# A change to a kernel

A Trainium2 kernel in raw Bass. Each change is traced through the code before it is run; then its result is given, and at the end why.

## The inputs

From the reference program:

~~~python
D_MODEL = 2048
BATCH = 1
SEQ = 512
DEPTH = 1
CHUNK = 64
N_PREV_CHUNKS = 8
BAND = N_PREV_CHUNKS + 1
REL_CLIP = 128
A_HEADS = 8
A_HEAD_DIM = 128
A_WIDTH = A_HEADS * A_HEAD_DIM
LRU_WIDTH = 512
LRU_BLOCKS = 8
LRU_BLOCK_DIM = LRU_WIDTH // LRU_BLOCKS
CONV_WIDTH = 4
LRU_C = 8.0
N_MEM = 256
C_HEADS = 4
C_HEAD_DIM = 128
C_WIDTH = C_HEADS * C_HEAD_DIM
MIX_WIDTH = A_WIDTH + LRU_WIDTH + C_WIDTH
IN_WIDTH = 3 * A_WIDTH + 2 * LRU_WIDTH + C_WIDTH
N_BRANCHES = 3
PEER_HEADS = 8
N_KEYS = 128
N_EXPERTS = N_KEYS * N_KEYS
PEER_QDIM = 256
PEER_HALF = PEER_QDIM // 2
PEER_TOPK = 16
TOK_BLOCK = 128
EPS = 1e-6
NEG = -1e30
kernel_name = "hybrid_chunk_attn_rglru_memxattn_peer"
~~~

The reference program's inputs, by name, type and shape:

~~~text
x: float32 [1, 512, 2048]
mem: float32 [1, 256, 2048]
norm1_g: float32 [2048]
w_in: float32 [2048, 4608]
attn_q_norm_g: float32 [128]
attn_k_norm_g: float32 [128]
rel_bias: float32 [8, 257]
conv_w: float32 [4, 512]
conv_b: float32 [512]
lru_wa: float32 [8, 64, 64]
lru_ba: float32 [512]
lru_wx: float32 [8, 64, 64]
lru_bx: float32 [512]
lru_lambda: float32 [512]
mem_norm_g: float32 [2048]
w_mem_kv: float32 [2048, 1024]
xq_norm_g: float32 [128]
xk_norm_g: float32 [128]
w_gate: float32 [2048, 6144]
b_gate: float32 [6144]
w_branch: float32 [2048, 2048]
w_o: float32 [2048, 2048]
norm2_g: float32 [2048]
w_peer_q: float32 [2048, 2048]
peer_keys: float32 [8, 2, 128, 128]
peer_u: float32 [16384, 2048]
peer_v: float32 [16384, 2048]
~~~

## The kernel

This version passes the check below. Parts that the changes do not touch are left out, as marked.

~~~python
from contextlib import ExitStack
import concourse.bass as bass
import numpy as np
from concourse import mybir
F32 = mybir.dt.float32
U32 = mybir.dt.uint32
F32R = mybir.dt.float32r
ALU = mybir.AluOpType
ACT = mybir.ActivationFunctionType
AX_X = mybir.AxisListType.X
P = 128
D = 2048
KC = D // P
S = 512
TT = S // P
MEM = 256
MT = MEM // P
CHUNK = 64
HA = 8
HC = 4
DH = 128
LC = 4
TAPS = 4
# ... lines 24 to 31 left out
NX = 16
# ... lines 33 to 42 left out
EPS = 1e-6
# ... lines 44 to 46 left out
SLOTS = 4
# ... lines 48 to 59 left out
S_QC = T_QC - T_LRU
# ... lines 61 to 71 left out
W_PIECES, G_PIECES = 6, 4
# ... lines 73 to 77 left out
N_FIRST = sum(FIRST_ROWS)
N_DOT, N_ADD = 2 * JG + len(MORE_DOT), 2 * JG + len(MORE_ADD)
N_LOOP = 5
G_TURN, T_LAST, N_TURN = 6, 5, 10
# ... lines 82 to 90 left out
    before, behind, n = [[] for _ in range(NH)], [[] for _ in range(NH)], 2
# ... lines 92 to 101 left out
def parts_split(n, half=1):
    return n + 1 if isinstance(n, int) and n < R_V else 2 * n - R_V + half + 1
class Steps:
    def __init__(self, eng, sem):
        self.eng, self.sem, self.start, self.n, self.turn, self.per = eng, sem, 0, 0, None, 0
    def loop(self, turn, per, first=0):
# ... lines 108 to 111 left out
    def did(self, ins):
        ins.then_inc(self.sem, 1)
        self.n += 1
        return self.n
    def wait(self, n=None):
        n = self.start + (self.n if n is None else n)
        self.eng.wait_ge(self.sem, n if self.turn is None else self.turn * self.per + n)
def hybrid_block(nc, x_t, mem_t, g1, g2, gmem, head_g, w_memk, w_memv, w_qk, w_lru_in, w_v, rel_rev,
                 lru_w, lru_vec, w_mix, b_gate, w_o, w_pq, keys, w_exp, u_rows, v_rows, out_t):
    ctx = ExitStack()
    with ctx:
        def sb(name, shape, dt=F32):
            return ctx.enter_context(nc.sbuf_tensor(name, shape, dt))
        def sem(name):
            return ctx.enter_context(nc.semaphore(name))
        ones = sb("ones", [P, P])
        ident = sb("ident", [P, P])
        iota = sb("iota", [P, P])
        vecs = sb("vecs", [P, 3 * KC])
        hgain = sb("hgain", [P, 4])
        bgate = sb("bgate", [P, 3 * KC])
# ... lines 133 to 138 stand in the diff
        ssum = sb("ssum", [P, 2, TT])
        rinv = sb("rinv", [P, 2, TT])
        QM, KV, QC, GL, XL = 0, 4096, 12288, 14336, 16384
        MK, MV, TZ, Z = 18448, 19472, 20496, 22544
# ... lines 143 to 147 left out
        ring = [place(f"ring{i}", 64 + 8 * i, [16, P]) for i in range(SLOTS)]
# ... lines 149 to 156 left out
        w_hi = [place(f"w_hi{i}", 80 + 16 * i, [16, P], F32R) for i in range(2)]
        w_lo = [place(f"w_lo{i}", 88 + 16 * i, [16, P], F32R) for i in range(2)]
# ... lines 159 to 201 left out
        xsq = at(KV, KC, S)
        msq = at(QC, KC, MEM)
# ... lines 204 to 208 left out
        xl = at(XL, LC, S + TAPS - 1)
        mk = at(MK, HC, MEM)
        mv = at(MV, MT, HC * DH)
        rt = [at(Z + 1024 * i, S) for i in range(2)]
        sq = [at(Z + 1024 * i + 512, S) for i in range(2)]
        lw = at(TZ, 2, LC, P)
# ... lines 215 to 219 left out
        fill_sq = [place(f"fill_sq{i}", 199.0625 + 2 * i, [S]) for i in range(2)]
# ... lines 221 to 232 left out
        rtx = at(Z + 2048, S)
        sumsq = at(Z, S)
        sqx = at(Z + 512, S)
        rt2 = at(Z + 1024, S)
        h2 = [at(Z + 1536 + 512 * i, S) for i in range(2)]
# ... lines 238 to 255 left out
        bank = [ctx.enter_context(nc.psum_tensor(f"bank{i}", [P, S], F32)) for i in range(8)]
# ... lines 257 to 259 left out
        fill_ps = [bank[3][:, :], bank[7][:, :]]
# ... lines 261 to 267 left out
        const_made = sem("const_made")
        mem_sq, x_sq = sem("mem_sq"), sem("x_sq")
        mem_acc, x_acc = sem("mem_acc"), sem("x_acc")
        norm_ss = sem("norm_ss")
        norm_rt = sem("norm_rt")
        mem_h, h_ready = sem("mem_h"), sem("h_ready")
# ... lines 274 to 277 left out
        branch_high, branch_ready = sem("branch_high"), sem("branch_ready")
        x_back, m_hi_ok, m_ready = sem("x_back"), sem("m_hi_ok"), sem("m_ready")
# ... lines 280 to 287 stand in the diff
        rel_in, rel_filled, rel_out, bias_in, bias_ok = (
            sem("rel_in"), sem("rel_filled"), sem("rel_out"), sem("bias_in"), sem("bias_ok"))
# ... lines 290 to 303 left out
        qc_sq, qc_ss, qc_rt, qc_ok = sem("qc_sq"), sem("qc_ss"), sem("qc_rt"), sem("qc_ok")
# ... lines 305 to 307 left out
        h2_ready = sem("h2_ready")
        h2_made, h2_hi = sem("h2_made"), sem("h2_hi")
# ... lines 310 to 315 stand in the diff
            sem("g_shift"), sem("g_exp"), sem("route_ok"), sem("route_tr"), sem("route_copied"))
        ident_ok, tok_mm, tok_copied = sem("ident_ok"), sem("tok_mm"), sem("tok_copied")
# ... lines 318 to 342 left out
        def _(sync):
            def load(tile, src):
                if tile >= SLOTS:
                    sync.wait_ge(tile_done, tile - SLOTS + 1)
                slot = ring[tile % SLOTS][:, :, :].rearrange("p a b -> p (a b)")
# ... lines 348 to 354 left out
                sync.dma_start(xT[:, 4 * q:4 * q + 4, :], x_t[:, 4 * q:4 * q + 4, :]).then_inc(x_in[q], 16)
            for k in range(1, HC):
# ... lines 357 to 362 stand in the diff
                sync.wait_ge(tile_done, T_MV + k + 1)
                load_half(k, w_lru_in[k])
            def load_pairs(w, split, first, turns):
                with sync.Fori(0, turns) as t:
                    for k in range(2):
                        sync.wait_ge(quarter_lo, 8 * t + 4 * (split + k + 1))
                        load_half(k, row(w, 2 * t + first + k))
# ... lines 370 to 382 left out
            def load_raw(m, src):
                sync.wait_ge(split_lo, m - 1)
                sync.dma_start(ring[m_slot][:, :, :].rearrange("p a b -> p (a b)"), src).then_inc(raw_in[m_slot], 16)
            for m_slot in range(2):
                sync.wait_ge(quarter_lo, 4 * (S_WO + KC - 1 + m_slot))
                sync.dma_start(ring[m_slot][:, :, :].rearrange("p a b -> p (a b)"), w_pq[m_slot]).then_inc(raw_in[m_slot], 16)
            def load_tile(n, src, slot, number=None):
                sync.wait_ge(split_lo, n - 1 if number is None else number)
                sync.dma_start(ring[slot][:, :, :].rearrange("p a b -> p (a b)"), src).then_inc(raw_in[slot], 16)
# ... lines 392 to 448 left out
            def load_gelus(g, a, pieces=range(G_PIECES)):
                tiles = JG // G_PIECES
                for p in pieces:
                    sync.dma_start(act_in[a][:, tiles * p:tiles * (p + 1), 0:ND],
                                   gel_dram[bass.ds(JG * g + tiles * p, tiles)].rearrange("j p n -> p j n")).then_inc(act_raw[a], 16)
# ... lines 454 to 503 left out
        def _(pool):
            nc.gpsimd.memset(ident[:, :], 0.0).then_inc(pool_step, 1)
            pool.iota(iota[:, :], [[1, P]], base=0, channel_multiplier=0,
                      allow_small_or_imprecise_dtypes=True).then_inc(const_made, 1)
# ... lines 508 to 515 stand in the diff
                    pool.wait_ge(quarter_hi, 4 * number + q + 1)
                    nc.gpsimd.tensor_tensor(p_lo[:, part, :], ring[slot][:, part, :], p_hi[:, part, :].bitcast(F32),
                                            ALU.subtract).then_inc(quarter_lo, 1)
# ... lines 519 to 528 left out
            def v_stage(h):
                if h < HA:
                    nc.gpsimd.tensor_copy(vs[h % 2], vA[:, :, h * DH:(h + 1) * DH]).then_inc(at_a.staged_v, 1)
                else:
                    j = h - HA
                    nc.gpsimd.tensor_copy(vs[h % 2][:, 0:MT, :], mv[:, :, j * DH:(j + 1) * DH]).then_inc(at_c.staged_v, 1)
            def fill_low(i):
                number, q = S_QC + 1 + i // 4, i % 4
                part = slice(4 * q, 4 * q + 4)
                pool.wait_ge(quarter_hi, 4 * number + q + 1)
                nc.gpsimd.tensor_tensor(p_lo[:, part, :], ring[number % 2][:, part, :], p_hi[:, part, :].bitcast(F32),
                                        ALU.subtract).then_inc(quarter_lo, 1)
# ... lines 541 to 547 left out
            pool.wait_ge(v_copied, MT + 2 * TT)
# ... lines 549 to 576 left out
            nc.gpsimd.memset(sumsq, 0.0).then_inc(x2_sum, 1)
            def add_square(c):
# ... lines 579 to 583 left out
                nc.gpsimd.tensor_tensor(sumsq, sumsq, sqx, ALU.add).then_inc(x2_sum, 1)
# ... lines 585 to 588 left out
            low_part(1, S_WO + KC - 1)
            add_square(KC - 2)
            def low(n, b):
# ... lines 592 to 597 stand in the diff
                for b in range(2):
                    low(2 * t + b, b)
            low(R_DVE - 1, (R_DVE - 1) % 2)
            pool.wait_ge(x_ready, 2)
            for k in range(NS):
                part, of = slice(NX * k, NX * k + NX), slice(NX * k, NX * k + NX)
                pool.dma_start(x_idx[part, :], x_of[P - NX:, of]).then_inc(x_put, 16)
                pool.dma_start(x_w[part, :], x_wof[P - NX:, of]).then_inc(x_put, 16)
            def column(index, i, b):
                nc.gpsimd.tensor_copy(g_col[b][:, :], index[:, bass.ds(i, 1), :].rearrange("p a h -> p (a h)")).then_inc(gath_col, 1)
            def gather(first, rows, index, t, following=None):
                for b in range(4):
                    pool.wait_ge(gath_col, 4 * t + b + 1 + first)
                    for half in range(2):
                        to = 2 * (b % 2) + half
                        pool.wait_ge(gath_free, 8 * t + 2 * b + half + 1 + 2 * first)
# ... lines 614 to 642 left out
        def _(act_e):
            def f(out, in_, func=ACT.Copy, **kw):
                return nc.scalar.activation(out, in_, func, **kw)
            for dst, src in ((vecs[:, 0:KC], g1), (vecs[:, KC:2 * KC], g2), (vecs[:, 2 * KC:], gmem),
# ... lines 647 to 663 stand in the diff
            def head_root(n, width, number):
                act_e.wait_ge(head_ss, number)
                f(rt[n % 2][:, 0:width], bank[4 + n % 2][:, 0:width], ACT.Sqrt, scale=1.0 / DH,
                  bias=eps[:, 0:1]).then_inc(head_rt, 1)
            for k in range(HC):
                act_e.wait_ge(tile_done, T_MK + k + 1)
                f(mk[:, k, :], bank[k][:, 0:MEM]).then_inc(acc_copied, 1)
                if k >= 2:
                    act_e.wait_ge(head_ss, k - 1)
                f(sq[k % 2][:, 0:MEM], bank[k][:, 0:MEM], ACT.Square).then_inc(head_sq, 1)
                if k >= 2:
                    act_e.wait_ge(head_ok, k - 1)
                if k == 0:
# ... lines 677 to 683 stand in the diff
                            rext[:, :].unsqueeze(1).to_broadcast([HA, P, EXT])).then_inc(rel_out, 16)
            for c in range(KC):
                act_e.wait_ge(h_made, c + 1)
                f(norm_hi[:, c, :], hT[:, c, :]).then_inc(h_high, 1)
            def high_part(slot, number, tiles, used, quarters=range(4)):
                act_e.wait_ge(pair_in[slot], 16 * tiles)
                for q in quarters:
                    if q < 3:
                        act_e.wait_ge(part_used, 3 * number + q - 2)
                    else:
                        act_e.wait_ge(tile_done, used)
                    part = slice(4 * q, 4 * q + 4)
                    f(p_hi[:, part, :], ring[slot][:, part, :]).then_inc(quarter_hi, 1)
            act_e.wait_ge(tile_done, T_MV + 3)
            act_e.wait_ge(pair_in[0], 16)
            for q in range(4):
                f(p_hi[:, 4 * q:4 * q + 4, :], ring[0][:, 4 * q:4 * q + 4, :]).then_inc(quarter_hi, 1)
            act_e.wait_ge(tile_done, T_MV + 4)
            for m in range(MT):
                f(mv[:, m, :], bank[2 + m][:, :]).then_inc(v_copied, 1)
            high_part(1, 1, 1, T_LRU + 1)
            act_e.wait_ge(vec_in, 16 * 6)
            act_e.wait_ge(lam_abs, 1)
# ... lines 707 to 713 stand in the diff
                two_ahead(T_LRU + k)
            act_e.wait_ge(h_ready, KC)
            def gate_pair(p):
                side = p // 2
                for k in (2 * (p % 2), 2 * (p % 2) + 1):
                    act_e.wait_ge(lru_mm, LC * side + k + 1)
                    if side and k == 0:
                        act_e.wait_ge(conv_ok, LC)
                    f((rg, ig)[side][:, k, :], bank[6 + k % 2][:, :], ACT.Sigmoid, bias=lvec[:, 5 + side, k:k + 1]
                      ).then_inc(lru_sig, 1)
                if side == 0:
                    act_e.wait_ge(sp_ok, 1)
                    for k in (2 * p, 2 * p + 1):
                        act_e.wait_ge(lru_sig, k + 1)
                        f(rg[:, k, :], rg[:, k, :], ACT.Tanh, scale=sp[:, 5, k:k + 1]).then_inc(lru_tanh, 1)
            for t in range(N_QK // 4):
                for k in range(4):
                    act_e.wait_ge(tile_done, 4 * t + T_QK + k + 1)
                    f(head_place(t, k), bank[k][:, :]).then_inc(acc_copied, 1)
                    act_e.wait_ge(head_ss, 4 * t + k + HC - 1)
                    f(sq[k % 2], bank[k][:, :], ACT.Square).then_inc(head_sq, 1)
# ... lines 735 to 740 left out
                    if t == 2:
                        act_e.wait_ge(lru_m2, k + 1)
                        f(rg[:, k, :], rg[:, k, :], ACT.Sqrt).then_inc(lru_mult, 1)
# ... lines 744 to 767 left out
            def copies(h):
# ... lines 769 to 776 left out
                else:
                    for kt in range(MT):
                        act_e.wait_ge(at_c.turned, MT * (h - HA) + (MT if kt else 1))
                        f(pTc[kt], bank[4 + kt][:, :]).then_inc(at_c.probsT, 1)
            def fill_high(i):
                number, k = S_QC + 1 + i // 4, i // 4
                high_part(number % 2, number, number // 2 + 1, T_LRU + number, (i % 4,))
                if i % 4 == 3:
# ... lines 785 to 788 left out
                    if k < HC:
                        f(qkc[:, k, :], fill_ps[k % 2]).then_inc(acc_copied, 1)
                        f(fill_sq[k % 2][:, :], fill_ps[k % 2], ACT.Square).then_inc(qc_sq, 1)
                    else:
                        f(fill_sq[k % 2][:, :], fill_ps[k % 2], ACT.Gelu_apprx_tanh).then_inc(gl_gelu, 1)
                if i % 4 == 2 and 1 <= k <= HC:
                    act_e.wait_ge(qc_ss, k)
                    f(fill_sq[(k - 1) % 2][:, :], fill_ps[(k - 1) % 2], ACT.Sqrt, scale=1.0 / DH,
                      bias=eps[:, 0:1]).then_inc(qc_rt, 1)
            for h in range(2):
                exps(h)
                fill_high(h)
            for h in range(NH):
# ... lines 802 to 832 left out
            with act_e.Fori(0, KC // 2 - 1) as t:
                for k in range(2):
# ... lines 835 to 847 stand in the diff
            act_e.wait_ge(keys_in, 16)
            def high_ahead(n, b):
                act_e.wait_ge(raw_in[b], n * 8 + (32 - 8 * b))
                f(w_hi[b][:, :, :], ring[b][:, :, :]).then_inc(split_hi, 1)
            def gelu(e, n, b, first=False):
                act_e.wait_ge(tile_done, n + T_PQ + 1)
                if not first:
# ... lines 855 to 865 left out
            def third_high(q):
                part = slice(4 * q, 4 * q + 4)
                f(w_hi[0][:, part, :], ring[0][:, part, :]).then_inc(third_hi if q < 3 else split_hi, 1)
# ... lines 869 to 930 left out
            def high_half(n, b, half):
                part = slice(half * (KC // 2), (half + 1) * (KC // 2))
                f(w_hi[b][:, part, :], ring[b][:, part, :]).then_inc(split_hi, 1)
# ... lines 934 to 970 left out
        def _(dve):
            v = nc.vector
            st = Steps(dve, dve_step)
            def step(ins):
                st.did(ins)
                st.wait()
            v.memset(ones[:, :], 1.0).then_inc(const_made, 1)
            v.memset(eps[:, :], EPS).then_inc(const_made, 1)
            for q in range(1, 4):
                dve.wait_ge(mem_sq, q + 1)
                if q > 1:
# ... lines 982 to 993 stand in the diff
            v.scalar_tensor_tensor(out=sp[:, 0, :], in0=lam, scalar=-1.0, in1=lam, op0=ALU.mult, op1=ALU.max).then_inc(lam_abs, 1)
            def head_norm(n, dst, width, gain, number):
                dve.wait_ge(head_rt, number)
                r = rt[n % 2][:, 0:width]
                st.did(v.reciprocal(r, r))
                st.wait()
                v.scalar_tensor_tensor(out=dst, in0=dst, scalar=gain, in1=r, op0=ALU.mult, op1=ALU.mult
                                       ).then_inc(head_ok, 1)
            for q in range(1, 4):
                dve.wait_ge(x_sq, q + 1)
                if q > 1:
                    dve.wait_ge(x_acc, q - 1)
                v.tensor_tensor(xsq[:, 0:4, :], xsq[:, 0:4, :], xsq[:, 4 * q:4 * q + 4, :], ALU.add).then_inc(x_acc, 1)
            for k in range(HC):
                head_norm(k, mk[:, k, :], MEM, hgain[:, 3:4], k + 1)
                if k == 1:
                    dve.wait_ge(norm_rt, 2)
                    step(v.reciprocal(rtx, rtx))
            for c in range(KC + 1):
                if c < KC:
                    v.scalar_tensor_tensor(out=hT[:, c, :], in0=xT[:, c, :], scalar=vecs[:, c:c + 1],
                                           in1=rtx, op0=ALU.mult, op1=ALU.mult).then_inc(h_made, 1)
                if c:
                    dve.wait_ge(h_high, c)
                    v.tensor_tensor(norm_lo[:, c - 1, :], hT[:, c - 1, :], norm_hi[:, c - 1, :].bitcast(F32),
                                    ALU.subtract).then_inc(h_ready, 1)
            dve.wait_ge(lam_exp, 1)
            y, z, z2, s4 = sp[:, 1, :], sp[:, 2, :], sp[:, 3, :], sp[:, 4, :]
            step(v.tensor_scalar(z, y, 2.0, None, ALU.add))
            step(v.reciprocal(z, z))
            step(v.tensor_tensor(z, z, y, ALU.mult))
            step(v.tensor_tensor(z2, z, z, ALU.mult))
            step(v.memset(s4, 1.0 / 17))
            for odd in (15, 13, 11, 9, 7, 5, 3, 1):
                step(v.tensor_tensor(s4, s4, z2, ALU.mult))
# ... lines 1029 to 1032 left out
            v.tensor_tensor(sp[:, 5, :], s4, z, ALU.add).then_inc(sp_ok, 1)
# ... lines 1034 to 1099 left out
            def scale(h):
# ... lines 1101 to 1112 left out
            def fill_end(i):
# ... lines 1114 to 1120 left out
                if i % 4 == 3 and k >= HC:
                    dve.wait_ge(gl_gelu, k - HC + 1)
                    v.tensor_tensor(gl[:, k - HC, :], gl[:, k - HC, :], fill_sq[k % 2][:, :], ALU.mult).then_inc(gl_ok, 1)
# ... lines 1124 to 1136 left out
            for k in range(KC):
# ... lines 1138 to 1141 left out
                v.tensor_tensor(branch_lo[k], branches[k], branch_hi[k].bitcast(F32), ALU.subtract).then_inc(branch_ready, 1)
            def merge(c):
# ... lines 1144 to 1149 left out
                st.wait()
                v.tensor_tensor(merged[:, bass.ds(c, 1), :].rearrange("p a s -> p (a s)"), sig[:, 0, :], sig[:, 2, :],
                                ALU.add).then_inc(merged_ok, 1)
# ... lines 1153 to 1165 left out
            def add_x(t, k):
                dve.wait_ge(tile_done, 4 * t + T_WO + k + 1)
                xk = xT[:, bass.ds(4 * t + k, 1), :].rearrange("p a s -> p (a s)")
                v.tensor_tensor(xk, xk, bank[k][:, :], ALU.add).then_inc(x2_ok, 1)
# ... lines 1170 to 1172 left out
            for k in range(4):
                if k == 3:
                    dve.wait_ge(split_hi, 1)
                    v.tensor_tensor(w_lo[1][:, :, :], ring[0][:, :, :], w_hi[1][:, :, :].bitcast(F32), ALU.subtract
                                    ).then_inc(split_lo, 1)
# ... lines 1178 to 1194 stand in the diff
                                    ).then_inc(h2_ready, 1)
            dve.wait_ge(const_made, 4)
            for q in range(4):
                part = slice(4 * q, 4 * q + 4)
                if q < 3:
                    dve.wait_ge(third_hi, q + 1)
                else:
                    dve.wait_ge(split_hi, 3)
                v.tensor_tensor(w_lo[0][:, part, :], ring[0][:, part, :], w_hi[0][:, part, :].bitcast(F32), ALU.subtract
                                ).then_inc(third_lo if q < 3 else split_lo, 1)
            v.tensor_copy(ident_r[:, :], ident[:, :]).then_inc(ident_ok, 1)
            dve.sem_inc(sc_free, 4)
            def best16(groups):
                def pause():
                    st.wait()
# ... lines 1210 to 1222 left out
            with dve.Fori(0, PH // 2) as t:
                st.loop(t, 2 * (15 * TT + 10))
                for e in range(2):
# ... lines 1226 to 1241 left out
                    st.wait()
# ... lines 1243 to 1245 left out
                    st.wait()
                    for side in range(2):
                        dst = route[:, side, :, bass.ds(2 * t + e, 1), :].rearrange("p m a k -> p m (a k)")
# ... lines 1249 to 1309 left out
            def low_half(b, n, half):
                part = slice(half * (KC // 2), (half + 1) * (KC // 2))
# ... lines 1312 to 1391 left out
            def turn(g, q):
                if q < T_LAST:
                    first = N_FIRST + N_DOT * G_TURN
# ... lines 1395 to 1420 left out
            done = 0
            for n in range(R_TAB + NTB + 1, R_V + 2):
# ... lines 1423 to 1427 left out
                for i in range(done, done + FIRST_ROWS[n - R_TAB - NTB - 1]):
                    a_u_row(i)
                    done = i + 1
# ... lines 1431 to 1458 left out
            v.tensor_tensor(xT[:, :, ND:TM], xT[:, :, ND:TM], bank[4][:, 0:KC * NX].rearrange("p (a n) -> p a n", a=KC),
                            ALU.add).then_inc(tail_added, 1)
            for b in range(4):
                dve.wait_ge(tail_tr, b + 2)
                v.tensor_tensor(xT[:, 4 * b:4 * b + 4, TM:], xT[:, 4 * b:4 * b + 4, TM:],
                                bank[b][:, :].rearrange("p (a n) -> p a n", a=4), ALU.add).then_inc(tail_added, 1)
        @block.tensor
        def _(pe):
            def mm(out, lhsT, rhs, start=True, stop=True):
                return nc.tensor.matmul(out, lhsT, rhs, start=start, stop=stop)
            def project(n, out, rhs):
                landed(pe, n)
                for k in range(KC):
                    ins = mm(out, ring[n % SLOTS][:, k, :], rhs(k), start=(k == 0), stop=(k == KC - 1))
                ins.then_inc(tile_done, 1)
            def head_sum(n, width, number):
                pe.wait_ge(head_sq, number)
# ... lines 1476 to 1484 stand in the diff
                ins = mm(bank[0][:, 0:MEM], ring[0][:, c, :], memT[:, c, :], start=(c == 0), stop=(c == KC - 1))
            ins.then_inc(tile_done, 1)
            for k in range(HC):
                if k:
                    project(T_MK + k, bank[k][:, 0:MEM], lambda c: memT[:, c, :])
                if k:
                    if k >= 3:
                        pe.wait_ge(head_rt, k - 2)
                    head_sum(k - 1, MEM, k)
                if k == 1:
                    pe.wait_ge(x_acc, 3)
                    pe.wait_ge(norm_rt, 1)
                    for c in range(4):
                        ins = mm(bank[6][:, :], ones[:, :], xsq[:, c, :], start=(c == 0), stop=(c == 3))
                    ins.then_inc(norm_ss, 1)
            pe.wait_ge(head_rt, HC - 2)
            head_sum(HC - 1, MEM, HC)
            pe.wait_ge(acc_copied, HC)
            pe.wait_ge(head_sq, HC)
            for n in range(4):
                landed(pe, T_MV + n)
                w = ring[n][:, :, :].rearrange("p (c a) b -> p c (a b)", c=4)
                for c in range(4):
                    for m in range(MT):
                        ins = mm(bank[2 + m][:, :], memT[:, 4 * n + c, m * P:(m + 1) * P], w[:, c, :],
                                 start=(n == 0 and c == 0), stop=(n == 3 and c == 3))
                ins.then_inc(tile_done, 1)
            def split_mm(out, wh, wl, rh, rl, start, stop):
                mm(out, wh, rh, start=start, stop=False)
                mm(out, wh, rl, start=False, stop=False)
                return mm(out, wl, rh, start=False, stop=stop)
            def project_split(number, out, r_hi, r_lo, between=None):
                for q in range(4):
                    pe.wait_ge(quarter_lo, 4 * number + q + 1)
# ... lines 1519 to 1525 left out
            def lru_gates(p):
                side = p // 2
                pe.wait_ge(lw_in, 64)
                for k in (2 * (p % 2), 2 * (p % 2) + 1):
# ... lines 1530 to 1532 left out
                    mm(bank[6 + k % 2][:, :], lw[:, side, k, :], xc[:, k, :]).then_inc(lru_mm, 1)
            for k in range(LC):
                if k == 2:
                    pe.wait_ge(v_copied, MT)
# ... lines 1537 to 1572 left out
            def head_scores(h):
# ... lines 1574 to 1578 left out
                else:
# ... lines 1580 to 1583 left out
                    for q in range(TT):
                        mm(cross_ps[q], qs[h % 2][:, q * P:(q + 1) * P], mk[:, j, :]).then_inc(at_c.scores, 1)
            def turn(h):
# ... lines 1587 to 1590 left out
                else:
                    pe.wait_ge(at_c.probsT, MT * (h - HA))
# ... lines 1593 to 1609 left out
            def mix_head(h):
# ... lines 1611 to 1617 left out
                else:
                    j = h - HA
                    pe.wait_ge(at_c.staged_v, j + 1)
                    for kt in range(MT):
                        pe.wait_ge(at_c.probsT, MT * j + kt + 1)
                        ins = mm(bank[4][:, :], vs[e][:, kt, :], pTc[kt], start=(kt == 0), stop=(kt == MT - 1))
                    ins.then_inc(at_c.mixed, 1)
            def fill(i):
# ... lines 1626 to 1631 left out
                for c in range(4 * q, 4 * q + 4):
                    ins = split_mm(fill_ps[k % 2], p_hi[:, c, :], p_lo[:, c, :], norm_hi[:, c, :], norm_lo[:, c, :],
                                   c == 0, c == KC - 1)
                ins.then_inc(part_used if q < 3 else tile_done, 1)
                if q == 1 and 1 <= k <= HC:
                    pe.wait_ge(qc_sq, k)
                    mm(fill_ps[(k - 1) % 2], ones[:, :], fill_sq[(k - 1) % 2][:, :]).then_inc(qc_ss, 1)
            pe.wait_ge(v_copied, MT + TT)
            for h in range(2):
                head_scores(h)
                if h:
                    pe.wait_ge(v_copied, MT + 2 * TT)
                fill(h)
# ... lines 1645 to 1654 left out
            with pe.Fori(0, KC) as c:
# ... lines 1656 to 1660 left out
                first = (0, HA, HA + LC, KC)
# ... lines 1662 to 1677 left out
                project_split(S_WO + k, bank[k][:, :], h_hi, h_lo)
            with pe.Fori(1, KC // 4) as t:
                for k in range(4):
# ... lines 1681 to 1689 stand in the diff
                for m in range(TT):
                    ins = mm(bank[4 + k][:, m * P:(m + 1) * P], qp[:, k, m * P:(m + 1) * P],
                             kys[:, bass.ds(n, 1), :].rearrange("p a n -> p (a n)"))
                ins.then_inc(pq_scores, 1)
            def query(t, k, n, b, first, pair=False):
                pe.wait_ge(split_lo, n + 1)
                for c in range(KC):
                    ins = split_mm(bank[k % 2][:, :], w_hi[b][:, c, :], w_lo[b][:, c, :], h_hi[:, c, :], h_lo[:, c, :],
# ... lines 1698 to 1708 left out
            def u_tile(e, n, b, out, first=False, between=None):
                pe.wait_ge(split_lo, n + 1)
                if not first:
                    pe.wait_ge(u_gelu, e - 1)
                for part in range(4):
                    ins = u_quarter(b, out, part)
                    if part == 1 and between is not None:
                        between()
                ins.then_inc(tile_done, 1)
            def last_scores(t, k, first):
                if not first:
                    pe.wait_ge(sc_copied, 4 * t + k - 3)
                scores(4 * t + k, k)
            def two_heads(t, first):
                for h in range(2):
                    for side in range(2):
# ... lines 1725 to 1734 stand in the diff
                        ins.then_inc(tile_done, 1)
            for part in range(4):
                if part < 3:
                    pe.wait_ge(third_lo, part + 1)
                else:
                    pe.wait_ge(split_lo, 3)
                ins = u_quarter(0, bank[BANK_U[0]][:, 0:ND], part)
                if part in (1, 2):
                    scores(part - 1, part - 1)
            ins.then_inc(tile_done, 1)
            for side in range(2):
                query(0, 2 + side, 3 + side, (1 + side) % 2, False, True)
# ... lines 1747 to 1749 left out
            for j in range(JG):
                n = R_U1 + j
                u_tile(n - E_R, n, n % 2, bank[BANK_U[n % 2]][:, 0:ND])
                if j == TOK_AFTER:
                    pe.wait_ge(ident_ok, 1)
                    pe.wait_ge(sc_copied, 2 * PH)
                    for c in range(KC):
                        dst = bank[4 + c // 4][:, (c % 4) * P:(c % 4 + 1) * P]
# ... lines 1758 to 1769 left out
            def tables(t, b, first, parts=4):
                n = 2 * t + b + R_TAB
                for q in range(4):
# ... lines 1773 to 1784 left out
                    if q == 0:
                        pe.wait_ge(split_lo, n + 1)
# ... lines 1787 to 1796 left out
            def x_tokens():
                pe.wait_ge(tab_copied, TAB_PARTS)
                for c in range(KC):
                    dst = bank[4 + c // 4][0:NX, (c % 4) * P:(c % 4 + 1) * P]
# ... lines 1801 to 1806 left out
            def v_product(a, c, j):
                b, part = (c // 2) % 2, JG * (c % 2) + j
# ... lines 1809 to 1856 left out
def layout(a):
# ... lines 1858 to 1861 left out
    lru_w = np.stack([a[n].reshape(LC, 2, 64, 64).transpose(1, 2, 0, 3) for n in ("lru_wa", "lru_wx")])
# ... lines 1863 to 1893 left out
~~~

## The check

Each version is built for the chip and then run in the instruction-level simulator with its race detector on. The run must end, and the outputs must be finite and agree with the reference within bounds. A version can fail by a data race, a semaphore race, a deadlock, NaN or inf, wrong values, a read of memory that it has not written, or a refusal by the build. The simulator fills memory that was never written with NaN and refuses most reads of bytes that still belong to an earlier tile.

## Change 1, to the kernel above

~~~diff
--- before.py
+++ after.py
@@ -133,6 +133,7 @@
         lvec = sb("lvec", [P, 8, LC])
         sp = sb("sp", [P, 6, LC])
         eps = sb("eps", [P, 1])
+        root = sb("root", [P, TT + 2])
         rext = sb("rext", [HA, EXT])
         smax = sb("smax", [P, 2, TT])
         nmax = sb("nmax", [P, 2, TT])
@@ -280,8 +281,8 @@
         acc_copied = sem("acc_copied")
         head_sq, head_ss, head_rt, head_ok = sem("head_sq"), sem("head_ss"), sem("head_rt"), sem("head_ok")
         lin_copied, v_copied = sem("lin_copied"), sem("v_copied")
-        xl_zero = sem("xl_zero")
-        lw_zero, lw_in = sem("lw_zero"), sem("lw_in")
+        zeroed = sem("zeroed")
+        lw_in = sem("lw_in")
         lam_abs, lam_exp, sp_ok = sem("lam_abs"), sem("lam_exp"), sem("sp_ok")
         conv_ok, lru_mm, lru_sig, lru_tanh, lru_m2, lru_mult, lru_ok = (
             sem("conv_ok"), sem("lru_mm"), sem("lru_sig"), sem("lru_tanh"), sem("lru_m2"), sem("lru_mult"), sem("lru_ok"))
@@ -310,6 +311,7 @@
         raw_in = [sem(f"raw_in{i}") for i in range(2)]
         split_hi, split_lo = sem("split_hi"), sem("split_lo")
         third_hi, third_lo, last_sq = sem("third_hi"), sem("third_lo"), sem("last_sq")
+        second_lo, diag_ok = sem("second_lo"), sem("diag_ok")
         keys_in, pq_copied, pq_scores, sc_copied, sc_free = (
             sem("keys_in"), sem("pq_copied"), sem("pq_scores"), sem("sc_copied"), sem("sc_free"))
         g_shift, g_exp, route_ok, route_tr, route_copied = (
@@ -357,6 +359,11 @@
                 load(T_MK + k, w_memk[k])
             for k in range(4):
                 load(T_MV + k, w_memv[k])
+            sync.wait_ge(zeroed, 2)
+            for side in range(2):
+                for half in range(2):
+                    sl = slice(64 * half, 64 * half + 64)
+                    sync.dma_start(lw[sl, side, :, sl], lru_w[side, half]).then_inc(lw_in, 16)
             def load_half(slot, src):
                 sync.dma_start(ring[slot][:, :, :].rearrange("p a b -> p (a b)"), src).then_inc(pair_in[slot], 16)
             for k in range(2):
@@ -508,8 +515,8 @@
             pool.wait_ge(pool_step, 1)
             pool.affine_select(out=ident[:, :], in_=ident[:, :], compare_op=ALU.not_equal, fill=1.0, base=0,
                                pattern=[[-1, P]], channel_multiplier=1).then_inc(const_made, 1)
-            nc.gpsimd.memset(xl[:, :, 0:TAPS - 1], 0.0).then_inc(xl_zero, 1)
-            nc.gpsimd.memset(lw, 0.0).then_inc(lw_zero, 1)
+            nc.gpsimd.memset(xl[:, :, 0:TAPS - 1], 0.0).then_inc(zeroed, 1)
+            nc.gpsimd.memset(lw, 0.0).then_inc(zeroed, 1)
             def low_part(slot, number):
                 for q in range(4):
                     part = slice(4 * q, 4 * q + 4)
@@ -592,6 +599,12 @@
                 pool.wait_ge(split_hi, n + 1)
                 nc.gpsimd.tensor_tensor(w_lo[b][:, :, :], ring[b][:, :, :], w_hi[b][:, :, :].bitcast(F32),
                                         ALU.subtract).then_inc(split_lo, 1)
+            pool.wait_ge(split_lo, 1)
+            pool.wait_ge(split_hi, 2)
+            for q in range(4):
+                part = slice(4 * q, 4 * q + 4)
+                nc.gpsimd.tensor_tensor(w_lo[0][:, part, :], ring[1][:, part, :], w_hi[0][:, part, :].bitcast(F32), ALU.subtract
+                                        ).then_inc(second_lo if q < 3 else split_lo, 1)
             pool.wait_ge(split_lo, 3)
             low(3, 1)
             with pool.Fori(2, R_DVE // 2) as t:
@@ -647,17 +660,13 @@
                              (hgain[:, :], head_g), (bgate[:, :], b_gate), (lvec[:, :, :], lru_vec)):
                 act_e.dma_start(dst, src).then_inc(vec_in, 16)
             act_e.dma_start(rext[:, P - 1:], rel_rev).then_inc(rel_in, 16)
-            act_e.wait_ge(lw_zero, 1)
-            for side in range(2):
-                for half in range(2):
-                    sl = slice(64 * half, 64 * half + 64)
-                    act_e.dma_start(lw[sl, side, :, sl], lru_w[side, half]).then_inc(lw_in, 16)
+            act_e.wait_ge(const_made, 4)
+            f(root[:, TT:TT + 1], eps[:, 0:1], ACT.Sqrt)
             for q in range(4):
                 act_e.wait_ge(mem_in[q], 16)
                 f(msq[:, 4 * q:4 * q + 4, :], memT[:, 4 * q:4 * q + 4, :], ACT.Square).then_inc(mem_sq, 1)
-            act_e.wait_ge(const_made, 4)
             act_e.wait_ge(norm_ss, 1)
-            f(rt[0][:, 0:MEM], bank[6][:, 0:MEM], ACT.Sqrt, scale=1.0 / D, bias=eps[:, 0:1]).then_inc(norm_rt, 1)
+            f(root[:, 0:MT], bank[6][:, 0:MT], ACT.Sqrt, scale=1.0 / D, bias=eps[:, 0:1]).then_inc(norm_rt, 1)
             for q in range(4):
                 act_e.wait_ge(x_in[q], 16)
                 f(xsq[:, 4 * q:4 * q + 4, :], xT[:, 4 * q:4 * q + 4, :], ACT.Square).then_inc(x_sq, 1)
@@ -677,7 +686,7 @@
                     act_e.wait_ge(mem_h, KC)
                 head_root(k, MEM, k + 1)
                 if k == 1:
-                    act_e.wait_ge(norm_ss, 2)
+                    act_e.wait_ge(norm_ss, 3)
                     f(rtx, bank[6][:, :], ACT.Sqrt, scale=1.0 / D, bias=eps[:, 0:1]).then_inc(norm_rt, 1)
             act_e.wait_ge(rel_filled, 1)
             act_e.dma_start(rel_dram.ap().rearrange("p h n -> h p n"),
@@ -707,7 +716,7 @@
             f(sp[:, 1, :], sp[:, 0, :], ACT.Exp, scale=-1.0).then_inc(lam_exp, 1)
             def two_ahead(n, quarters=range(4)):
                 high_part(n % 2, n + 2 - T_LRU, (n - T_LRU) // 2 + 2, n + 2, quarters)
-            act_e.wait_ge(xl_zero, 1)
+            act_e.wait_ge(zeroed, 1)
             for k in range(LC):
                 act_e.wait_ge(tile_done, T_LRU + k + 1)
                 f(xl[:, k, TAPS - 1:], bank[k][:, :]).then_inc(lin_copied, 1)
@@ -835,13 +844,14 @@
                     high_part(1 - k, 2 * t + S_WO + 1 + k, t + (S_WO + 1 + k) // 2 + 1, 2 * t + T_WO + k + 1)
             high_part(1, S_WO + KC - 1, (S_WO + KC) // 2, T_WO + KC - 1)
             act_e.dma_start(kys, keys).then_inc(keys_in, 16)
+            f(root[:, TT + 1:], eps[:, 0:1], ACT.Sqrt)
             act_e.wait_ge(raw_in[0], 16)
             f(w_hi[1][:, :, :], ring[0][:, :, :]).then_inc(split_hi, 1)
             act_e.wait_ge(raw_in[1], 16)
             act_e.wait_ge(tile_done, T_PQ)
             f(w_hi[0][:, :, :], ring[1][:, :, :]).then_inc(split_hi, 1)
-            act_e.wait_ge(norm_ss, 3)
-            f(rt2, bank[6][:, :], ACT.Sqrt, scale=1.0 / D, bias=eps[:, 0:1]).then_inc(norm_rt, 1)
+            act_e.wait_ge(norm_ss, 4)
+            f(root[:, 0:TT], bank[6][:, 0:TT], ACT.Sqrt, scale=1.0 / D, bias=eps[:, 0:1]).then_inc(norm_rt, 1)
             for c in range(KC):
                 act_e.wait_ge(h2_made, c + 1)
                 f(h_hi[:, c, :], h2[c % 2]).then_inc(h2_hi, 1)
@@ -982,12 +992,18 @@
                     dve.wait_ge(mem_acc, q - 1)
                 v.tensor_tensor(msq[:, 0:4, :], msq[:, 0:4, :], msq[:, 4 * q:4 * q + 4, :], ALU.add).then_inc(mem_acc, 1)
             dve.wait_ge(vec_in, 16 * 6)
-            dve.wait_ge(norm_rt, 1)
-            st.did(v.reciprocal(rt[0][:, 0:MEM], rt[0][:, 0:MEM]))
-            st.wait()
+            def diagonals(dst, number, done, tiles):
+                dve.wait_ge(norm_rt, number)
+                step(v.reciprocal(root[:, 0:tiles], root[:, 0:tiles]))
+                for m in range(tiles):
+                    v.tensor_scalar(dst[:, m * P:(m + 1) * P], ident[:, :], root[:, m:m + 1], None, ALU.mult
+                                    ).then_inc(diag_ok, 1)
+                dve.wait_ge(norm_ss, done)
+            dve.wait_ge(const_made, 4)
+            diagonals(rt[0], 1, 2, MT)
             for c in range(KC):
                 v.scalar_tensor_tensor(out=memT[:, c, :], in0=memT[:, c, :], scalar=vecs[:, 2 * KC + c:2 * KC + c + 1],
-                                       in1=rt[0][:, 0:MEM], op0=ALU.mult, op1=ALU.mult).then_inc(mem_h, 1)
+                                       in1=bank[7][:, 0:MEM], op0=ALU.mult, op1=ALU.mult).then_inc(mem_h, 1)
             dve.wait_ge(rel_in, 16)
             v.tensor_copy(rext[:, 0:P - 1], rext[:, P - 1:P].to_broadcast([HA, P - 1])).then_inc(rel_filled, 1)
             lam = lvec[:, 7, :]
@@ -1178,17 +1194,13 @@
                 add_x(KC // 4 - 1, k)
             dve.wait_ge(x2_ok, KC)
             v.tensor_tensor(h2[0], xT[:, KC - 1, :], xT[:, KC - 1, :], ALU.mult).then_inc(last_sq, 1)
-            dve.wait_ge(split_hi, 2)
-            v.tensor_tensor(w_lo[0][:, :, :], ring[1][:, :, :], w_hi[0][:, :, :].bitcast(F32), ALU.subtract
-                            ).then_inc(split_lo, 1)
-            dve.wait_ge(norm_rt, 3)
-            step(v.reciprocal(rt2, rt2))
+            diagonals(rt2, 3, 5, TT)
             for c in range(KC + 1):
                 if c < KC:
                     if c >= 2:
                         dve.wait_ge(h2_ready, c - 1)
                     v.scalar_tensor_tensor(out=h2[c % 2], in0=xT[:, c, :], scalar=vecs[:, KC + c:KC + c + 1],
-                                           in1=rt2, op0=ALU.mult, op1=ALU.mult).then_inc(h2_made, 1)
+                                           in1=bank[7][:, :], op0=ALU.mult, op1=ALU.mult).then_inc(h2_made, 1)
                 if c:
                     dve.wait_ge(h2_hi, c)
                     v.tensor_tensor(h_lo[:, c - 1, :], h2[(c - 1) % 2], h_hi[:, c - 1, :].bitcast(F32), ALU.subtract
@@ -1476,9 +1488,16 @@
                 mm(bank[4 + n % 2][:, 0:width], ones[:, :], sq[n % 2][:, 0:width]).then_inc(head_ss, 1)
             pe.wait_ge(const_made, 4)
             pe.wait_ge(mem_acc, 3)
-            for c in range(4):
-                ins = mm(bank[6][:, 0:MEM], ones[:, :], msq[:, c, :], start=(c == 0), stop=(c == 3))
+            for m in range(MT):
+                for c in range(4):
+                    ins = mm(bank[6][:, m:m + 1], msq[:, c, m * P:(m + 1) * P], ones[:, 0:1], start=(c == 0), stop=(c == 3))
             ins.then_inc(norm_ss, 1)
+            def spread_roots(diag, first, tiles):
+                for m in range(tiles):
+                    pe.wait_ge(diag_ok, first + m + 1)
+                    ins = mm(bank[7][:, m * P:(m + 1) * P], ones[:, :], diag[:, m * P:(m + 1) * P])
+                ins.then_inc(norm_ss, 1)
+            spread_roots(rt[0], 0, MT)
             landed(pe, T_MK)
             for c in range(KC):
                 pe.wait_ge(mem_h, c + 1)
@@ -1681,9 +1700,12 @@
                     pe.wait_ge(x2_ok, 4 * t + k - 3)
                     project_split(4 * t + S_WO + k, bank[k][:, :], h_hi, h_lo)
             pe.wait_ge(x2_sum, KC)
-            mm(bank[6][:, :], ones[:, :], sumsq, start=True, stop=False)
             pe.wait_ge(last_sq, 1)
-            mm(bank[6][:, :], ones[:, :], h2[0], start=False, stop=True).then_inc(norm_ss, 1)
+            for m in range(TT):
+                mm(bank[6][:, m:m + 1], sumsq[:, m * P:(m + 1) * P], ones[:, 0:1], start=True, stop=False)
+                ins = mm(bank[6][:, m:m + 1], h2[0][:, m * P:(m + 1) * P], ones[:, 0:1], start=False, stop=True)
+            ins.then_inc(norm_ss, 1)
+            spread_roots(rt2, MT, TT)
             pe.wait_ge(keys_in, 16)
             def scores(n, k):
                 pe.wait_ge(pq_copied, n + 1)
@@ -1725,10 +1747,15 @@
                         query(t, 2 * h + side, 6 * t + 3 * h + side, (h + side) % 2, first)
                     u_tile(2 * t + h, 6 * t + 3 * h + 2, h, bank[BANK_U[h]][:, 0:ND], first,
                            lambda: last_scores(t, 2 * h + 1, first))
-            pe.wait_ge(split_lo, 2)
+            pe.wait_ge(split_lo, 1)
             for c in range(KC):
                 pe.wait_ge(h2_ready, c + 1)
                 for k in range(2):
+                    if k and c % 4 == 0:
+                        if c < 12:
+                            pe.wait_ge(second_lo, c // 4 + 1)
+                        else:
+                            pe.wait_ge(split_lo, 2)
                     ins = split_mm(bank[k][:, :], w_hi[1 - k][:, c, :], w_lo[1 - k][:, c, :], h_hi[:, c, :], h_lo[:, c, :],
                                    c == 0, c == KC - 1)
                     if c == KC - 1:
~~~

### Trace

1. Hunks in order.
 - `root = sb("root", [P, TT + 2])`: six fp32 columns, 24 bytes per partition.
 - `xl_zero` and `lw_zero` become `zeroed`; `second_lo` and `diag_ok` are new.
 - The sync queue gains the four `lw` DMAs; ACT loses them.
 - Pool: both memsets increment `zeroed`; four quarter subtracts into `w_lo[0]` are added.
 - ACT: two one-column Sqrts, small roots into `root`, renumbered `norm_ss` waits.
 - DVE: `diagonals` writes `rt[0]` and `rt2`; `in1` comes from `bank[7]`; the whole-tile `w_lo[0]` subtract goes.
 - PE: column sums into `bank[6][:, m:m+1]`, `spread_roots` into `bank[7]`, finer waits in the first query pair.

2. `norm_ss` count. PE increments it in program order: memory sums 1, memory spread 2, x sums 3, x2 sums 4, x2 spread 5. ACT waits for 1, 3 and 4; DVE waits for 2 and 5. `norm_rt` remains 1, 2, 3 from ACT. `diag_ok` reaches 2 after the memory part, and `first` = MT = 2 makes the second call wait for 3, 4, 5, 6. All numbers agree.

3. Memory sums. `mm(bank[6][:, m:m+1], msq[:, c, m*P:(m+1)*P], ones[:, 0:1])` gives one sum per token on that token's partition, out [128, 1] from lhsT [128, 128] and rhs [128, 1], fp32 into PSUM. Does the start of m=1 spoil column 0? The Trainium skill's PSUM page states that `first_mm` clears the bits of the bank and not its data. Group m=0 ends at c=3 before m=1 starts, so nothing more accumulates into column 0. For x2, each m runs start on `sumsq` and then accumulates `h2[0]` into the same column before the next m; the order is right.

4. Roots to a broadcast. ACT writes `root[:, 0:2]` with scale 1/D and eps. DVE waits `norm_rt`, runs the reciprocal under `step`, whose `st.wait()` makes the result visible, then multiplies `ident` by `root[:, m:m+1]`. `ident` is complete because `dve.wait_ge(const_made, 4)` covers both DVE memsets and both Pool instructions. `ones.T @ diag` puts root of token n in column n of every partition. For m=0 columns 0..127, m=1 columns 128..255; in the x2 call m=3 fills 384..511. Each later start clears bits only. The values are the former reciprocals.

5. Is the new operand legal? `scalar_tensor_tensor` has in0 in SBUF, in1 in `bank[7]`, and a pointer scalar in `vecs`: one PSUM tensor input, allowed for DVE. The output is in SBUF.

6. `bank[7]` ownership. In the memory part, DVE reads it for c=0..15, and PE's first project waits `mem_h` up to 16, so every later PE writer follows those reads. Before the x2 spread, PE waits `diag_ok` 3, which DVE sends after `norm_rt` 3 from ACT; readers of earlier contents earlier in either queue are therefore past. Afterwards PE's query loop waits `h2_ready` 16, which DVE sends after its last read of the bank, and inside the loop only banks 0 and 1 are written. No bank conflict arises.

7. Reused SBUF. Can `head_root(0)` overwrite `rt[0]` while PE reads the diagonal? ACT waits `mem_h` KC there, DVE sent those after `norm_ss` 2, so PE had finished. `h2[0]` is overwritten at c=0 only after `norm_ss` 5, by which time PE has read the squares. `rt2` is written by DVE after `norm_rt` 3, behind everything ACT had ordered. ACT's second write of `root[:, 0:4]` follows `mem_h` KC, hence DVE's first reads. Columns 4 and 5 are written once each and read by nobody; `eps` is set by the earlier `const_made` wait.

8. `bank[6]`: the x matmul into the full bank waits `norm_rt` 1, so ACT has read columns 0 and 1. The x2 sums begin where the old matmul stood, after one more wait.

9. `lw` move. Pool memsets `xl`, then `lw`. `zeroed` 1 serves `xl` and `zeroed` 2 serves `lw`. Could the second complete first? Each Pool core takes its share in order, and an instruction is complete only when all eight cores are, so no. Sync waits 2, then issues four DMAs, 64 in total, and PE waits `lw_in` 64. The preceding sync loads end with tile 7, waiting `tile_done` 4, which needs no `lw`. No cycle.

10. Split of the second query tile. DVE sends `split_lo` 1 at k == 3. Pool waits for it and for `split_hi` 2, then sends `second_lo` 1, 2, 3 and `split_lo` 2. `split_hi` 2 comes from ACT after `raw_in[1]` and `tile_done` T_PQ, so `ring[1]` has landed and the old contents under `w_lo[0]` are free. PE at k=1: c=0 waits `second_lo` 1, c=4 waits 2, c=8 waits 3, c=12 waits `split_lo` 2. Quarter indices 0-3, 4-7, 8-11, 12-15 match. k=0 uses `w_hi[1]`, `w_lo[1]`, covered by `split_lo` 1.

11. Question: can DVE's third `split_lo` increment overtake Pool's second? DVE's third part waits `third_hi` from ACT, which writes `w_hi[0]`. The caller of `third_high` is left out, but that write must follow PE's reads of `w_hi[0]`, and the printed release for those is the `tile_done` of k=1 at c=15. PE reaches it only past `split_lo` 2. On that basis the order is Pool's increment, PE, ACT, DVE, which also keeps DVE's overwriting of `w_lo[0]` behind Pool's write.

12. Does `split_lo` 2 cover all four reads of `ring[1]` for a reload? `load_tile` waits `split_lo` n-1, which is 2 for n=3. By the per-core order in step 9, completion of q=3 implies q=0..2 finished on every core.

13. Progress. Pool's block follows `add_square(KC - 2)`, which needs x2_ok for tile 14 at most; DVE sends that before k == 3. ACT's `split_hi` 2 needs only PE's WO tiles. DVE no longer waits `split_hi` 2, and no x2 norm wait depends on Pool's split. The final `x2_sum` is sent before Pool's block. No circular wait appears.

14. Space and the remainder: `root` adds 24 bytes and semaphores rise by one net; the total cannot be formed from the printed lines. The riskiest access is DVE's read of `bank[7]` as a broadcast, closed by `dve.wait_ge(norm_ss, done)` before and the `h2_ready` / `mem_h` waits after. The mixed owner of `split_lo` is second, closed by `tile_done` of the second query with the call site unseen. No printed line yields a fault; the forecast is a pass.

Verdict before the run: it passes the check (chance of passing: 85 in 100).

### Result

The version passed the check. It also gave the right result on a Trainium2 chip.

## Why change 1 passed

A near version failed with a semaphore race:

~~~text
SemaphoreRace: Pool (I-1379) increments semaphore 200:split_lo from 1 to 2 and is not ordered after SP (I-354)'s wait for it >= 1, which can be met by DVE (I-5551) (incremented it to 1) and also by this update: on hardware the wait may pass after either.
~~~

From that version to this one (the hunks that bear on the fault; 22 others are left out):

~~~diff
--- before.py
+++ after.py
@@ -594,4 +600,5 @@
                 nc.gpsimd.tensor_tensor(w_lo[b][:, :, :], ring[b][:, :, :], w_hi[b][:, :, :].bitcast(F32),
                                         ALU.subtract).then_inc(split_lo, 1)
+            pool.wait_ge(split_lo, 1)
             pool.wait_ge(split_hi, 2)
             for q in range(4):
~~~

`split_lo` is the weak place because its first two increments now come from two engines (Pool's `low` already made later ones). In the kernel before the change DVE made its first two increments in program order; now DVE makes the first, after writing `w_lo[1]` from `ring[0]`, and Pool's last quarter makes the second, after writing `w_lo[0]` from `ring[1]`. A wait for 1 must mean that DVE has finished. `pool.wait_ge(split_lo, 1)` ensures it: Pool cannot increment until DVE has.

The near version already had Pool's four quarters, gated by `pool.wait_ge(split_hi, 2)` alone. ACT sends that, and it says nothing about DVE's subtract. The message names the result: Pool (I-1379) takes `split_lo` from 1 to 2, while SP (I-354) waits for >= 1, which DVE (I-5551) or Pool could satisfy. SP's wait is likely a ring refill through `load_tile`, whose calls are left out. If Pool came first, that refill could land while DVE still reads `ring[0]`.

The deciding rule is the message's: a wait must not be satisfiable by either of two unordered increments. Whether Pool would really overtake DVE on a chip was not run for the near version.

The trace in hindsight. The forecast was right. Step 10 decided it by recording that Pool waits for `split_lo` 1, but it did not say what breaks otherwise. Step 11 asked only about the third increment and never set SP's wait for >= 1 against Pool's second.

Step 13 is false in "ACT's `split_hi` 2 needs only PE's WO tiles": ACT also waits for `raw_in[0]` and `raw_in[1]`, 16 each, from SP's loads. Progress still holds.

Step 11's order rests on the left-out caller of `third_high`; step 12 on left-out `load_tile` calls; step 9's "tile 7" on left-out tile constants. The pass settles those doubts for the simulator, and the chip run gave the right result.

To carry over. When one of a semaphore's increments moves to another engine, check every wait at the lower values: the new producer's increment must be ordered after the earlier one, as Pool's wait for `split_lo` 1 does here, or after each such wait; otherwise a wait can be met by the wrong producer.
